# A change to a kernel

A Trainium2 kernel in raw Bass. Each change is traced through the code before it is run; then its result is given, and at the end why.

## The inputs

From the reference program:

~~~python
D_MODEL = 1024
BATCH = 1
SEQ = 256
DEPTH = 2
CTX_LEN = 256
GRID_W = 64
HEAD_DIM = 64
ROPE_THETA = 10000.0
EPS = 1e-6
NEG_INF = -1e30
D_FF = 2816
N_BRANCH = 4
BRANCH_W = 256
WA_Q_HEADS = 4
WA_KV_HEADS = 2
WA_WINDOW = 128
WA_BLOCK = 128
NA_HEADS = 4
NA_ROWS = 8
NA_COLS = 16
NA_QCOLS = 16
NA_KCOLS = 32
GA_Q_HEADS = 4
GA_KV_HEADS = 2
GA_BLOCK = 128
SSM_HEADS = 4
SSM_HEAD_DIM = 64
SSM_GROUPS = 2
SSM_STATE = 128
SSM_CONV = 5
SSM_CHUNK = 128
SSM_INNER = SSM_HEADS * SSM_HEAD_DIM
SSM_CONV_CH = SSM_INNER + 2 * SSM_GROUPS * SSM_STATE
IN_SIZES = (WA_Q_HEADS * HEAD_DIM, WA_KV_HEADS * HEAD_DIM, WA_KV_HEADS * HEAD_DIM,
            NA_HEADS * HEAD_DIM, NA_HEADS * HEAD_DIM, NA_HEADS * HEAD_DIM,
            GA_Q_HEADS * HEAD_DIM, GA_KV_HEADS * HEAD_DIM, GA_KV_HEADS * HEAD_DIM,
            SSM_INNER, SSM_CONV_CH, 2 * SSM_HEADS,
            N_BRANCH * D_MODEL)
kernel_name = 'hybrid_flow_backbone'
~~~

The reference program's inputs, by name, type and shape:

~~~text
x: float32 [1, 256, 1024]
c: float32 [1, 1024]
ctx: float32 [1, 256, 1024]
c_ctx: float32 [1024]
w_mod: float32 [2, 1024, 9216]
b_mod: float32 [2, 9216]
norm_ffn1: float32 [2, 1024]
ffn1_w_gate: float32 [2, 1024, 2816]
ffn1_w_up: float32 [2, 1024, 2816]
ffn1_w_down: float32 [2, 2816, 1024]
norm_mix: float32 [2, 1024]
w_in: float32 [2, 1024, 6920]
b_gate: float32 [2, 4096]
attn_sink: float32 [2, 4]
na_rpb: float32 [2, 4, 15, 31]
qk_norm_q: float32 [2, 64]
qk_norm_k: float32 [2, 64]
ssm_conv_w: float32 [2, 5, 768]
ssm_conv_b: float32 [2, 768]
ssm_dt_bias: float32 [2, 2, 4]
ssm_a_log: float32 [2, 2, 4]
ssm_d: float32 [2, 4]
ssm_norm: float32 [2, 256]
w_branch: float32 [2, 4, 256, 1024]
w_out: float32 [2, 1024, 1024]
norm_ffn2: float32 [2, 1024]
ffn2_w_gate: float32 [2, 1024, 2816]
ffn2_w_up: float32 [2, 1024, 2816]
ffn2_w_down: float32 [2, 2816, 1024]
final_norm: float32 [1024]
~~~

## The kernel

This version passes the check below. Parts that the changes do not touch are left out, as marked.

~~~python
from contextlib import ExitStack
import math
import numpy as np
import concourse.bass as bass
from concourse import mybir
F32 = mybir.dt.float32
F32R = mybir.dt.float32r
ALU = mybir.AluOpType
ACT = mybir.ActivationFunctionType
AX_X = mybir.AxisListType.X
P = 128
LAYERS = 2
D = 1024
DC = D // P
LAT, CTX = 256, 256
TOK = LAT + CTX
# ... lines 17 to 100 left out
    def done(self, ins, step=None):
        ins.then_inc(self.sem, self.by)
        self.count += self.by
        self.values[self.name, step] = self.count
    def mark(self, step):
        self.values[self.name, step] = self.count
    def wait(self, eng, step):
        eng.wait_ge(self.sem, self.values.get((self.name, step), self.by))
# ... lines 109 to 118 left out
GROUP = 4
MAC_GROUPS = [(0, chunk) for chunk in range(MOD_FIRST, MOD_CHUNKS, GROUP)] + [(1, chunk) for chunk in range(0, MOD_CHUNKS, GROUP)]
MAC_PHASES = {(0, 1): range(0, 14), (0, 2): range(14, 24), (1, 1): range(24, 32)}
def group_streams(g):
    l, chunk = MAC_GROUPS[g]
    return range(1) if l == LAYERS - 1 and chunk >= 5 * DC else range(2)
# ... lines 125 to 172 left out
def build(nc, values, x, c, ctx_tokens, c_ctx, w_mod, b_mod, norm_ffn1, ffn1_w_gate, ffn1_w_up, ffn1_w_down,
# ... lines 174 to 195 left out
    with ExitStack() as ctx:
        def sb(name, shape, dt=F32, where=ctx):
            return where.enter_context(nc.sbuf_tensor(name, shape, dt))
        def signal(name, by=1):
            return Signal(nc, ctx, name, values, by)
        X = sb("X", [P, DC, TOK])
# ... lines 202 to 218 left out
        spread_odd = sb("spread_odd", [P, 2, TOK])
        gstage = sb("gstage", [P, 2, TOK])
# ... lines 221 to 258 left out
            with ExitStack() as mixer:
                K = sb("K", [P, 14, TOK], F32, mixer)
                v_tok = sb("v_tok", [P, 4, 4 * P], F32, mixer)
                x_tok = sb("x_tok", [P, 4, 2 * P], F32, mixer)
                k_swap = sb("k_swap", [P, 2, TOK], F32, mixer)
            with ExitStack() as merge:
                y_hi = sb("y_hi", [P, 8, TOK], F32R, merge)
                y_lo = sb("y_lo", [P, 8, TOK], F32R, merge)
                more_gates = sb("more_gates", [P, 6, TOK], F32, merge)
        with ExitStack() as region:
            x_in = sb("x_in", [P, 4, D], F32, region)
            pack1 = sb("pack1", [P, LAYERS, P], F32, region)
            cond_in = sb("cond_in", [2 * DC, P], F32, region)
            pack2 = sb("pack2", [PACK2, LAYERS, P], F32, region)
            mod_late = [sb(f"mod_late{s}", [P, 2, TOK], F32, region) for s in range(3)]
        bias_rows = nc.dram_tensor("bias_rows", (LAYERS, 4, 2 * ROWS - 1, GRID_W, P), F32, kind="Internal").ap()
        last_gates = nc.dram_tensor("last_gates", (D,), F32, kind="Internal").ap()
        cum_rows = nc.dram_tensor("cum_rows", (LAYERS, 8, TOK), F32, kind="Internal").ap()
        gate_rows = nc.dram_tensor("gate_rows", (LAYERS, STORED, P, TOK), F32, kind="Internal").ap()
        bank = [ctx.enter_context(nc.psum_tensor(f"bank{b}", [P, TOK], F32)) for b in range(8)]
        def mod_rows(j):
            if 4 <= j < 8:
                return raw[j - 4][:, :, :].rearrange("p r c -> p (r c)").rearrange("p (k n) -> p k n", k=2)
            return (mod_early + [None] * 4 + wm + mod_late + wm[0:2])[j][:, :, :]
        def const(name):
            lo, hi = CONST_COLS[name]
            return cst[:, lo:hi]
        def chunk(c):
            return Q[:, QCHUNKS.index(c)] if c in QCHUNKS else K[:, KCHUNKS.index(c)]
        loaded = [ctx.enter_context(nc.semaphore(f"loaded{s}")) for s in range(SLOTS)]
        unit_done = ctx.enter_context(nc.semaphore("unit_done"))
        hi_made = ctx.enter_context(nc.semaphore("hi_made"))
        lo_made = ctx.enter_context(nc.semaphore("lo_made"))
        hi_used = ctx.enter_context(nc.semaphore("hi_used"))
        silu_done = ctx.enter_context(nc.semaphore("silu_done"))
        inner_made = ctx.enter_context(nc.semaphore("inner_made"))
        inner_hi_made = ctx.enter_context(nc.semaphore("inner_hi_made"))
        inner_lo_made = ctx.enter_context(nc.semaphore("inner_lo_made"))
        half_inner = signal("half_inner")
        half_hi = signal("half_hi")
        half_lo = signal("half_lo")
        added = ctx.enter_context(nc.semaphore("added"))
        mod_copied = ctx.enter_context(nc.semaphore("mod_copied"))
        wm_loaded = [signal(f"wm_loaded{s}", 16) for s in range(3)]
        mac_dve = signal("mac_dve")
# ... lines 304 to 309 stand in the diff
        start_loads = signal("start_loads", 16)
        const_loads = signal("const_loads", 16)
        cond_loads = signal("cond_loads", 16)
        pack_loads = signal("pack_loads", 16)
        layer_loads = signal("layer_loads", 16)
        bias_loads = signal("bias_loads", 16)
        rows_written = signal("rows_written", 16)
        out_stored = signal("out_stored", 16)
        gate_row_stored = signal("gate_row_stored", 16)
        row_loads = signal("row_loads", 16)
        res_turned = signal("res_turned")
        res_copied = ctx.enter_context(nc.semaphore("res_copied"))
        tokens_done = signal("tokens_done")
        gated = signal("gated")
        res_added = signal("res_added")
        res_squared = signal("res_squared")
        res_scaled = signal("res_scaled")
        res_root = signal("res_root")
        res_summed = signal("res_summed")
        res_inverse = signal("res_inverse")
        acts_finished = ctx.enter_context(nc.semaphore("acts_finished"))
        dves_finished = ctx.enter_context(nc.semaphore("dves_finished"))
        pe_start = signal("pe_start")
        start_copied = signal("start_copied")
        cond_ready = signal("cond_ready")
        vectors = signal("vectors")
        squares = signal("squares")
        summed = signal("summed")
        pooled = signal("pooled")
        sums = signal("sums")
        roots = signal("roots")
        normed = signal("normed")
        h_hi_made = signal("h_hi_made")
        h_made = signal("h_made")
        act_chain = signal("act_chain")
        dve_chain = signal("dve_chain")
        pool_chain = signal("pool_chain")
        projected = signal("projected")
        prep_done = signal("prep_done")
        prep_read = signal("prep_read")
        prepared = signal("prepared")
        act_read = signal("act_read")
        act_prepared = signal("act_prepared")
        conv_out = signal("conv_out")
# ... lines 354 to 418 left out
        spreads = (wa, spread_odd)
# ... lines 420 to 423 left out
        def last_gate(j):
            return (wa[:, 0, :], wa[:, 1, :], gstage[:, 0, :], gstage[:, 1, :])[j % 4]
# ... lines 426 to 455 left out
        inner_first = {}
        n_inner = 0
        for l in range(LAYERS):
            for ffn in (1, 2):
                for part, (_, n) in enumerate(PARTS):
                    inner_first[l, ffn, part] = n_inner
                    n_inner += n
        add_first = {}
        n_add = 0
        for l in range(LAYERS):
            for step in [(1, 0), (1, 1), (1, 2), "out", (2, 0), (2, 1), (2, 2)]:
                add_first[l, step] = n_add
                n_add += sweep_steps(l, step)
        COND_AT = 256 + 2 * PACK2
        def start_chunks(i):
            return (range(0, 2), range(2, 5), range(5, 8), ())[i]
        TURN_AT = 6
        def next_norm(l, name):
            if name == (1, 2):
                return (l, "mix"), TOK
            if name == "out":
                return (l, 2), tokens(l, "ffn2")
            if name == (2, 2):
                return ((l + 1, 1), TOK) if l + 1 < LAYERS else (None, 0)
            return None, 0
        n_roots = {next_norm(l, name)[0]: 3 * l + i for l in range(LAYERS) for i, name in enumerate([(1, 2), "out", (2, 2)])}
        def sum_bank(key, st):
            return bank[4 if key == (0, 1) and st == 1 else 6]
        def row_bank(i):
            return bank[4 + i % 2]
        RES_BANKS = [(0, 0, 4), (0, 1, 5), (1, 0, 7), (1, 1, 6)]
        def token_units(l, part):
            rows = PARTS[part][1]
            return [(first["down", l, 2, part] + j, j // (rows // 2), j % (rows // 2)) for j in range(rows)]
        scaled = (gstage, spread_odd)
        def half_cols(half):
            return slice(half * TOK, (half + 1) * TOK)
        def mod_col(chunk, st):
            return 2 * chunk + st
        def norm_vectors(key):
            return {1: 0, "mix": 1, 2: 2}[key[1]]
        def stream_cols(st):
            return slice(st * LAT, (st + 1) * LAT)
        def next_modulation(l, name, d):
# ... lines 500 to 506 stand in the diff
        mac_after, fold_after, gather_after, mac_slot = {}, {}, {}, {}
        for (l, ffn), groups in MAC_PHASES.items():
            u0 = first["up", l, ffn, 0]
            pace = (first["down", l, ffn, 2] - u0) / len(groups)
            for i, g in enumerate(groups):
                for h in range(DC // 2):
                    mac_slot[g, h] = (i * (DC // 2) + h) % 3
                    mac_after.setdefault(u0 + int(pace * (i + h / (DC // 2))), []).append((g, h))
                at_unit = u0 + int(pace * (i + 1)) + 2
                fold_after.setdefault(at_unit, []).append(g)
                for at_portion in PORTIONS:
                    if at_portion != (0, "in") and portion_group(*at_portion) == g:
                        gather_after[at_unit + 2] = at_portion
        @block.sync
        def _(sp):
            def columns(w, l, col, rows=None, row0=0):
                v = w[l].rearrange("(c p) n -> p c n", p=P)
                if rows is not None:
                    v = v[:, row0:row0 + rows, :]
                return v[:, :, bass.ds(col, P)]
            def load(u, i, per, *sources):
                unit = units[u]
                if u >= SLOTS or not isinstance(i, int):
                    old = units[u - SLOTS + per[0]]
                    if old.kind == "mod":
                        sp.wait_ge(unit_done, SLOTS + unit.slot + 1)
                    else:
                        sp.wait_ge(lo_made, old.product - per[1] + 1 + i * per[1])
                for rows, src in sources:
                    sp.dma_start(raw[unit.slot][:, rows[0]:rows[1], :], src).then_inc(loaded[unit.slot], 16)
            def stage(u0, n, source):
                for j in range(SLOTS):
                    load(u0 + j, 0, (0, 0), *source(j))
                turns = (n - SLOTS) // SLOTS
                if turns > 0:
                    with sp.Fori(1, turns + 1) as i:
                        for j in range(SLOTS):
                            load(u0 + j, i, (SLOTS, SLOTS), *source(i * SLOTS + j))
                for j in range(SLOTS * (turns + 1), n):
                    load(u0 + j, 0, (0, 0), *source(j))
            cond_loads.done(sp.dma_start(cond_in[0:DC, :], c.rearrange("a (r c) -> (a r) c", c=P)))
            cond_loads.done(sp.dma_start(cond_in[DC:2 * DC, :], c_ctx.rearrange("(r c) -> r c", c=P)), "all")
            for l in range(LAYERS):
                if l == 0:
# ... lines 551 to 623 left out
        def _(pe):
# ... lines 625 to 757 left out
                        psum, hi, lo = banks[which][:, cols], h_hi[:, k, cols], h_lo[:, k, cols]
                        if which > 0 and (st, k) == (0, 0):
                            pe.wait_ge(hi_made, units[u].product + 1)
                        pe.matmul(psum, w_hi[s][:, k, :], hi, start=(k == 0), stop=False)
                        mm = pe.matmul(psum, w_hi[s][:, k, :], lo, start=False, stop=False)
                        if k == DC - 1 and last:
                            mm.then_inc(hi_used, 1)
                        if which > 0 and (st, k) == (0, 0):
                            pe.wait_ge(lo_made, units[u].product + 1)
                        mm = pe.matmul(psum, w_lo[s][:, k, :], hi, start=False, stop=(k == DC - 1))
                        if k == DC - 1 and last:
                            mm.then_inc(unit_done, 1)
            def h_rhs(n):
                return lambda k: (h_hi[:, k, 0:n], h_lo[:, k, 0:n])
            def sum_squares(key, st):
                cols = stream_cols(st)
                (summed if key == (0, 1) else pooled).wait(pe, (key, DC - 2, st))
                pe.matmul(sum_bank(key, st)[:, cols], const("ones"), wb[:, 1, cols], start=True, stop=False)
                squares.wait(pe, (key, DC - 1, st))
                mm = pe.matmul(sum_bank(key, st)[:, cols], const("ones"), wa[:, (DC - 1) % 2, cols], start=False, stop=True)
                sums.done(mm, (key, st))
            def modulation(i, j):
                mod_loaded[4 * i + j].wait(pe, None)
                if j == 0 and i >= 2:
                    pe.wait_ge(mod_copied, i - 1)
                two = mod_rows(4 * i + j)
                for k in (2 * j, 2 * j + 1):
                    rows = slice(32 * (k % 4), 32 * (k % 4) + 32)
                    mm = pe.matmul(row_bank(i)[rows, :], cact[:, k, :], two[:, k % 2, :], start=(k < 4), stop=(k >= 4))
                mm.then_inc(unit_done, 1)
            def turn_modulation(i):
                pe.wait_ge(mod_copied, i + 1)
                for q in range(GROUP):
                    c = mod_col(4 * i + q, 0)
                    mm = pe.matmul(bank[7][:, c:c + 2], scores[:, i % 2, q * P:(q + 1) * P], const("pick2"), start=True, stop=True)
                mm.then_inc(mod_turned, 1)
            def run_on(times):
                for _ in range(times):
                    pe.matmul(bank[5][:, 0:2 * P], const("ident"), cst[:, 0:2 * P], start=True, stop=True)
            def gather_macs(u):
                at_portion = gather_after.get(u)
                if at_portion is None:
                    return
                l, portion = at_portion
                r0, r1 = PORTIONS[at_portion][0:2]
# ... lines 803 to 809 stand in the diff
                    part = mac_parts[:, 0:n, 4 * r0:4 * r1].rearrange("p s (c q) -> p c s q", q=4)[:, :, :, q]
                    mm = pe.matmul(into, const("pick32"), part, start=True, stop=True)
                mac_gathered.done(mm, at_portion)
            def up(l, ffn, part, n):
                u0, c0 = first["up", l, ffn, part], inner_first[l, ffn, part]
                for i in range(PARTS[part][1] // 2):
                    if part == 0 and i == 0:
                        for j in range(2):
                            pe.wait_ge(silu_done if j == 0 else inner_made, c0)
                        first_quad(u0, n, (l, ffn))
                        if by_tokens(l, (ffn, part)):
                            roots.wait(pe, ((l, ffn), 0))
                            turn_residual(3)
                        continue
                    for j in range(4):
                        if i > 0:
                            read = silu_done if j % 2 == 0 else inner_made
                            pe.wait_ge(read, i * 2 + (c0 + j // 2 - 1))
                        product(*at(u0, j, i), bank[j][:, 0:n], DC, h_rhs(n))
                        gather_macs(u0 + 4 * i + j)
            def between(l, name, d):
                key, n = next_norm(l, name)
                if key and (l, name) in HALVED and d == DC:
                    sum_squares(key, 0)
                if key and (l, name) not in HALVED and d == DC - 1:
                    sum_squares(key, 0)
            def turn_residual(i):
                t, half, b = RES_BANKS[i]
                for k in range(4):
                    mm = pe.transpose(bank[b][:, k * P:(k + 1) * P], X[:, 4 * half + k, t * P:(t + 1) * P], const("ident"))
                res_turned.done(mm, b)
            def down_by_tokens(l, part):
                rows = PARTS[part][1]
                last_part = part == len(PARTS) - 1
                before = inner_first[l, 2, part]
                if part == 0:
                    pe.wait_ge(res_copied, len(RES_BANKS))
                for u, half, a in token_units(l, part):
                    s = w_slot[units[u].product]
                    wide_hi, wide_lo = (w[s][:, :, :].rearrange("p r c -> p (r c)").rearrange("p (k n) -> p k n", k=2) for w in (w_hi, w_lo))
                    pe.wait_ge(hi_made, units[u].product + 1)
                    last = last_part and a == rows // 2 - 1
                    def hi_terms(t):
                        for k in range(2):
                            c = 2 * a + k
# ... lines 855 to 1145 left out
        def _(act):
# ... lines 1147 to 1155 left out
            def root(key, psum_signal, step, psum, dst, scale):
                psum_signal.wait(act, step)
                roots.done(act.activation(dst, psum, ACT.Sqrt, bias=eps_col[0:psum.shape[0], 0:1], scale=scale), key)
# ... lines 1159 to 1191 left out
                            if ends_in_halves(l, ffn, part, 4 * i + j):
                                half_inner.wait(act, (l, ffn, part))
                                half_hi.done(act.activation(inner_hi[:, 2 * i + 1, 0:LAT], wb[:, 1, 0:LAT], ACT.Copy), (l, ffn, part))
                                cols = slice(LAT, n)
                            act.wait_ge(inner_made, i * 2 + (c + 1))
                            act.activation(inner_hi[:, bass.ds(i * 2 + j // 2, 1), cols], wb[:, (j // 2) % 2:(j // 2) % 2 + 1, cols],
                                           ACT.Copy).then_inc(inner_hi_made, 1)
                        scale_rows(u0 + 4 * i + j)
                        if by_tokens(l, (ffn, part)) and part == 0 and 4 <= 4 * i + j <= 7:
                            copy_residual(4 * i + j - 4)
                for i in range(PARTS[part][1] // 2):
                    body(i)
            def copy_residual(at_bank):
                t, half, b = RES_BANKS[at_bank]
                res_turned.wait(act, b)
                act.activation(res[:, t, half_cols(half)], bank[b][:, :], ACT.Copy).then_inc(res_copied, 1)
            def square_tokens(t, half):
                res_added.wait(act, (t, half))
                res_squared.done(act.activation(wa[:, t, :], res[:, t, half_cols(half)], ACT.Square, accum_out=ssq[:, t, half:half + 1]), (t, half))
            def token_splits(l, part):
                last_part = part == len(PARTS) - 1
                for j, (u, half, a) in enumerate(token_units(l, part)):
                    if last_part and j == 0:
                        act.activation(early_root[:, 7:8], eps_col[:, 0:1], ACT.Sqrt)
                    split_hi(act, w_next[units[u].product])
                    if last_part and j in (4, 5):
                        square_tokens(j - 4, 0)
                if last_part:
                    for t in range(2):
                        square_tokens(t, 1)
                        res_summed.wait(act, t)
                        res_squared.wait(act, (t, 1))
                        res_root.done(act.activation(ssq[:, t, 1:2], ssq[:, t, 1:2], ACT.Sqrt, bias=ssq[:, t, 2:3], scale=1.0 / D), t)
                    for t in range(2):
                        res_inverse.wait(act, t)
                        res_scaled.wait(act, (t, 0))
                        act.activation(res[:, t, half_cols(0)], scaled[0][:, t, :], ACT.Identity, scale=ssq[:, t, 3:4]).then_inc(acts_finished, 1)
            def scale_rows(u):
                for g, h in mac_after.get(u, ()):
                    if 1 not in group_streams(g):
                        continue
                    slot = mac_slot[g, h]
                    wm_loaded[slot].wait(act, (g, h))
                    for k in (2 * h, 2 * h + 1):
# ... lines 1236 to 1242 stand in the diff
                            elif g > 0:
                                mac_pool.wait(act, (g - 1, DC - 1))
                            dst = mac_scratch(k)
                        mac_scaled.done(act.activation(dst, wm[slot][:, k % 2, :], ACT.Identity, scale=cact[:, k, 1:2]), (g, k))
            def copy_modulation(i):
                act.wait_ge(unit_done, first["mod"] + 4 * i + 4)
                if i >= 2:
                    act.wait_ge(mod_turned, i - 1)
                act.activation(scores[:, i % 2, :], row_bank(i)[:, :], ACT.Copy).then_inc(mod_copied, 1)
            def block_splits(l, name, u0):
                key, n = next_norm(l, name)
                halved = (l, name) in HALVED
                for d in range(sweep_steps(l, name)):
                    if key and d == 0:
                        act.activation(early_root[:, n_roots[key]:n_roots[key] + 1], eps_col[:, 0:1], ACT.Sqrt)
                    split_hi(act, w_next[units[u0 + d].product])
                    if units[u0 + d].product == narrow - 3:
                        split_hi(act, narrow)
                    if key:
                        act.wait_ge(added, add_first[l, name] + d + 1)
                        square(key, d % DC, d // DC)
                        if halved and d == sweep_steps(l, name) - 1:
                            n = units[u0 + d].product + 3
                            if n - 2 in quads:
                                split_hi(act, n)
                        if halved and d == DC:
                            norm_root(key, 0)
                        if halved and d >= DC:
                            norm_hi(key, d - DC, 0)
                    scale_rows(u0 + d)
            def prepare(l, step, i):
                if step == "square":
                    c = NORMED[i]
                    n = in_tokens(l, c)
                    projected.wait(act, (l, c))
                    if i >= 2:
                        prep_done.wait(act, (l, "qk", i - 2))
                    squares.done(act.activation(wa[:, i % 2, 0:n], chunk(c)[:, 0:n], ACT.Square), (l, "qk", i))
                elif step == "qk":
                    n = in_tokens(l, NORMED[i])
                    prep_done.wait(act, (l, "qk", i))
                    if i >= 1:
                        prepared.wait(act, (l, "qk", i - 1))
                    act_read.done(act.activation(rstd[:, 0:n], bank[5][:, 0:n], ACT.Sqrt, bias=eps_col[:, 0:1], scale=1.0 / HD), (l, "qk", i))
# ... lines 1287 to 1324 left out
            for l in range(LAYERS):
# ... lines 1326 to 1385 left out
                def open_gate(idx, written, psum):
                    k, d = idx // DC, idx % DC
                    act.wait_ge(unit_done, written + 1)
                    if idx < STORED:
                        if idx >= 2:
                            gates_stored[idx % 2].wait(act, (l, idx - 2))
                        dst = gstage[:, idx % 2, :]
                    else:
# ... lines 1394 to 1399 left out
                        dst = last_gate(d)
                    gate_open.done(act.activation(dst[:, 0:n], psum, ACT.Tanh, scale=0.5,
# ... lines 1402 to 1424 left out
                def decays(step, g, s):
                    st = s // 2
                    for hh in range(2):
# ... lines 1428 to 1430 left out
                        if s >= 2:
                            spread.wait(act, (l, g))
                            for r, dst in enumerate((decay_f, decay_b)):
                                decayed.done(act.activation(dst[hh][:, 0:LAT], spreads[hh][:, r, 0:LAT], ACT.Exp,
                                                            bias=tct[:, s % 2, 4 * r + h:4 * r + h + 1]), (l, one))
                        if not (last_layer and st == 1):
                            for r, dst in enumerate((decay_f, decay_b)):
                                decay_arg.wait(act, (l, one, r))
                                decayed.done(act.activation(dst[hh][:, st * LAT:(st + 1) * LAT],
# ... lines 1440 to 1519 left out
        def _(dve):
# ... lines 1521 to 1553 left out
                    norm_invert(key, st)
                    for k in range(DC + 1):
                        if k < DC:
                            norm_scale(key, k, st)
                        if k >= 1:
                            norm_lo(key, k - 1, st)
                        if quad == narrow and k == 2:
                            split_lo(dve, quad + 3)
            def up(l, ffn, part, n):
                u0, c0 = first["up", l, ffn, part], inner_first[l, ffn, part]
                n0 = units[u0].product
                def body(i):
                    straight = isinstance(i, int)
                    for j in range(4):
                        _, ii, per = at(u0, j, i)
                        c = c0 + j // 2
                        b = (j // 2) % 2
                        split_lo(dve, w_next[n0 + 4 * i + j])
                        if j % 2 == 1:
                            dve.wait_ge(unit_done, u0 + j + 1 + i * 4)
                            dve.wait_ge(silu_done, i * 2 + (c + 1))
                            if not (straight and c + 2 * i < 2):
                                dve.wait_ge(inner_lo_made, i * 2 + (c - 1))
                            cols = slice(0, n)
                            if ends_in_halves(l, ffn, part, 4 * i + j):
                                half_inner.done(dve.tensor_tensor(wb[:, 1, 0:LAT], bank[3][:, 0:LAT], wa[:, 1, 0:LAT], ALU.mult), (l, ffn, part))
                                cols = slice(LAT, n)
                            dve.tensor_tensor(wb[:, b, cols], bank[j][:, cols], wa[:, b, cols], ALU.mult).then_inc(inner_made, 1)
                            if ends_in_halves(l, ffn, part, 4 * i + j):
                                half_hi.wait(dve, (l, ffn, part))
                                half_lo.done(dve.tensor_tensor(inner_lo[:, 2 * i + 1, 0:LAT], wb[:, 1, 0:LAT],
                                                               inner_hi[:, 2 * i + 1, 0:LAT].bitcast(F32), ALU.subtract), (l, ffn, part))
                        if j % 2 == 1:
                            dve.wait_ge(inner_hi_made, i * 2 + (c + 1))
                            at_chunk = bass.ds(i * 2 + j // 2, 1)
                            dve.tensor_tensor(inner_lo[:, at_chunk, cols], wb[:, b:b + 1, cols],
                                              inner_hi[:, at_chunk, cols].bitcast(F32), ALU.subtract).then_inc(inner_lo_made, 1)
                        multiply_add(u0 + 4 * i + j)
                        fold_macs(u0 + 4 * i + j)
                for i in range(PARTS[part][1] // 2):
                    body(i)
                    if (l, ffn, part, i) == (0, 1, 0, 3):
                        modulation_vectors(0, "gate")
            def multiply_add(u):
# ... lines 1598 to 1607 stand in the diff
                            ins = dve.tensor_scalar(acc, row, cact[:, k, 0:1], None, ALU.mult)
                        else:
# ... lines 1610 to 1625 stand in the diff
                for d in range(sweep_steps(l, name)):
                    late = halved and DC < d < sweep_steps(l, name) - 1
                    narrow_end = key and not halved and d >= DC - 2
                    if not halved and not narrow_end:
                        split_lo(dve, w_next[units[u0 + d].product])
                    for args in next_modulation(l, name, d):
                        modulation_vectors(*args)
                    dve.wait_ge(unit_done, u0 + d + 1)
                    for st in [d // DC] if halved else streams(n):
                        ins = dve.scalar_tensor_tensor(out=X[:, d % DC, stream_cols(st)], in0=bank[4 + d % 2][:, stream_cols(st)],
                                                       scalar=gatev[:, gate_i, d % DC, st:st + 1],
                                                       in1=X[:, d % DC, stream_cols(st)], op0=ALU.mult, op1=ALU.add)
                    ins.then_inc(added, 1)
                    if halved and not late or narrow_end:
                        split_lo(dve, w_next[units[u0 + d].product])
                    if units[u0 + d].product == narrow - 3:
                        split_lo(dve, narrow)
                    if halved and d == DC:
                        norm_invert(key, 0)
                    if halved and d >= DC:
                        norm_scale(key, d - DC, 0)
                        if d > DC:
                            norm_lo(key, d - DC - 1, 0)
                    if late:
                        split_lo(dve, w_next[units[u0 + d].product])
                    multiply_add(u0 + d)
                    fold_macs(u0 + d)
                if halved:
                    norm_lo(key, DC - 1, 0)
            def tokens_ready(t, half):
                if (t, half) == (0, 0):
                    row_loads.wait(dve, "all")
                    dve.wait_ge(res_copied, len(RES_BANKS))
                if t == 0:
                    tokens_done.wait(dve, (t, half))
                else:
                    dve.wait_ge(unit_done, token_units(LAYERS - 1, 2)[4 * half + 3][0] + 1)
            def gate_tokens(t, half):
                tokens_ready(t, half)
                gated.done(dve.tensor_tensor(wb[:, t, :], bank[4 + 2 * t + half][:, :], gate_all[:, half_cols(half)], ALU.mult), (t, half))
            def add_tokens(t, half):
                part = res[:, t, half_cols(half)]
                gated.wait(dve, (t, half))
                res_added.done(dve.tensor_tensor(part, part, wb[:, t, :], ALU.add), (t, half))
# ... lines 1670 to 1704 left out
            def modulation_vectors(l, portion):
# ... lines 1706 to 1713 left out
                halves = group_streams(portion_group(l, portion)) if portion != "in" else range(2)
# ... lines 1715 to 1726 left out
            def prepare(l, step, i):
                if step in ("v", "rope", "x", "tok", "cum", "tot", "cumtok"):
                    prep_done.wait(dve, (l, step, i))
                if step == "conv":
# ... lines 1731 to 1734 left out
                    acc = wb[:, i % 2, 0:nn].rearrange("p (s t) -> p s t", t=LAT)
                    for j in range(CONV):
                        src = padded[i % 2][:, 0:nn // LAT, j:j + LAT]
                        w = vec2[:, l, V_CONVW + 6 * j + i:V_CONVW + 6 * j + i + 1]
                        if j == 0:
                            ins = dve.tensor_scalar(acc, src, w, None, ALU.mult)
                        else:
                            ins = dve.scalar_tensor_tensor(out=acc, in0=src, scalar=w, in1=acc, op0=ALU.mult, op1=ALU.add)
# ... lines 1743 to 1753 left out
                elif step == "rope":
# ... lines 1755 to 1757 left out
                    work = gstage[:, i % 2, 0:LAT]
# ... lines 1759 to 1791 left out
            for l in range(LAYERS):
# ... lines 1793 to 1830 left out
                def bound(t):
                    br, i, st, qt = tasks[t]
                    nk = TOK if st == 0 else CTX
                    for hh in range(2):
# ... lines 1835 to 1840 left out
                        link(dve.reduce_max(smax[:, s, 0:1], bank[hh][:, 0:nk], AX_X))
# ... lines 1842 to 1960 left out
                    if st == 1:
                        split_lo(dve, w_next[units[first["branch", l, DC - 1]].product])
                    cols = stream_cols(st)
                    h_hi_made.wait(dve, (l, "merged", DC - 1, st))
                    h_made.done(dve.tensor_tensor(h_lo[:, DC - 1, cols], Q[:, DC - 1, cols], h_hi[:, DC - 1, cols].bitcast(F32), ALU.subtract),
                                (l, "merged", DC - 1, st))
                if nq == LAT:
                    split_lo(dve, w_next[units[first["branch", l, DC - 1]].product])
                add_block(l, "out", first["out", l], nq, 1)
                n = tokens(l, "ffn2")
                norm_block((l, 2), range(1) if last_layer else range(1, 2), units[first["up", l, 2, 0]].product)
                for part in range(len(PARTS)):
                    up(l, 2, part, n)
                    if by_tokens(l, (2, part)):
                        token_block(l, part)
                    else:
                        add_block(l, (2, part), first["down", l, 2, part], n, 2)
        @block.gpsimd
        def _(pool):
            pool.memset(eps_col[:, :], EPS)
            pool.memset(tokf[:, :, :], 0.0)
            pool.memset(tokb[:, :, :], 0.0)
            cleared.done(pool.memset(cact[:, :, :], 0.0), "all")
            def write_bias_row(i):
                l, h = i // 4, i % 4
                row = na_rpb[l, h, NA_ROWS - ROWS, 0:1]
                src = bass.AP(row.tensor, row.offset, [[2 * NA_COLS - 1, 2 * ROWS - 1], [0, GRID_W], [1, P]])
                rows_written.done(pool.dma_start(bias_rows[l, h], src), "all")
            def accumulate(l, ffn):
                groups = MAC_PHASES[l, ffn]
                pairs = [(g, h) for g in groups for h in range(DC // 2)]
                if ffn == 2:
                    merged_last.wait(pool, (l, streams(tokens(l, "merge"))[-1]))
                def load(i):
                    g, h = pairs[i]
                    layer, chunk = MAC_GROUPS[g]
                    wm_loaded[i % 3].done(pool.dma_start(
                        wm[i % 3][:, :, :], w_mod[layer].rearrange("(k p) n -> p k n", p=P)[:, 2 * h:2 * h + 2, chunk * P:(chunk + GROUP) * P]), (g, h))
                if groups[0] == 0:
                    pool.wait_ge(mod_turned, MOD_FIRST // 4)
                else:
                    mac_dve.wait(pool, (groups[0] - 1, DC - 1))
                    mac_pool.wait(pool, (groups[0] - 1, DC - 1))
                for i in range(3):
# ... lines 2005 to 2011 stand in the diff
                            if k > 1:
                                mac_pool.wait(pool, (g, k - 1))
                            mac_scaled.wait(pool, (g, k))
                            mac_pool.done(pool.tensor_tensor(acc, acc, mac_scratch(k), ALU.add), (g, k))
                    if i + 3 < len(pairs):
                        if 1 in group_streams(g):
                            mac_scaled.wait(pool, (g, 2 * h + 1))
                        mac_dve.wait(pool, (g, 2 * h + 1))
                        load(i + 3)
                    if (l, ffn) == (0, 1) and i % 4 == 3 and 16 <= i < 48:
                        write_bias_row(i // 4 - 4)
            def small_loads(l):
                if l > 0:
                    y_made.wait(pool, (l - 1, 7))
                layer_loads.done(pool.dma_start(sink8[:, :], attn_sink[l:l + 1, :].to_broadcast([P, 4])))
                layer_loads.done(pool.dma_start(dtv[:, 0:1], ssm_dt_bias[l].rearrange("a (b o) -> (a b) o", o=1)))
                layer_loads.done(pool.dma_start(dtv[:, 1:2], ssm_a_log[l].rearrange("a (b o) -> (a b) o", o=1)))
                layer_loads.done(pool.dma_start(wdt_raw[:, :, :], w_in[l].rearrange("(c p) n -> p c n", p=P)[:, :, DT_COL:GATE_COL]), l)
            def neighbourhood_bias(l):
                const_loads.wait(pool, "all")
                if l == 0:
                    rows_written.wait(pool, "all")
                else:
                    merged_last.wait(pool, (l - 1, streams(tokens(l - 1, "merge"))[-1]))
                for h in range(4):
                    for qr in range(ROWS):
                        t, a = qr // 2, qr % 2
                        src = bass.AP(bias_rows.tensor, bias_rows[l, h, ROWS - 1 - qr, 0, NA_COLS - 1:NA_COLS].offset,
                                      [[P - 1, GRID_W], [GRID_W * P, ROWS], [1, GRID_W]])
                        bias_loads.done(pool.dma_start(
                            nbias[a * GRID_W:(a + 1) * GRID_W, h, t, :].rearrange("p (r c) -> p r c", r=ROWS), src), l)
                bias_loads.wait(pool, l)
                convolved.wait(pool, (l, 4))
                tiles = [(h, t) for h in range(4) for t in range(2)]
                for h, t in tiles:
                    pool_chain.done(pool.tensor_tensor(nbias[:, h, t, :], nbias[:, h, t, :], const("nvalid"), ALU.mult), (l, h, t))
                for h, t in tiles:
                    pool_chain.wait(pool, (l, h, t))
                    bias_ready.done(pool.tensor_tensor(nbias[:, h, t, :], nbias[:, h, t, :], const("nneg"), ALU.add), l)
            def mixer_transfers(l):
                n = tokens(l, "q")
                tasks = attention_tasks(l == LAYERS - 1)
                for i in (1, 0):
                    prepared.wait(pool, (l, "rope", ROTATED.index(SWAPPED[i])))
                    for rows in range(2):
# ... lines 2057 to 2079 left out
                for idx in range(STORED):
# ... lines 2081 to 2084 left out
                    gates_stored[idx % 2].done(pool.dma_start(gate_rows[l, idx, :, 0:n], gstage[:, idx % 2, 0:n]), (l, idx))
# ... lines 2086 to 2160 left out
~~~

## The check

Each version is built for the chip and then run in the instruction-level simulator with its race detector on. The run must end, and the outputs must be finite and agree with the reference within bounds. A version can fail by a data race, a semaphore race, a deadlock, NaN or inf, wrong values, a read of memory that it has not written, or a refusal by the build. The simulator fills memory that was never written with NaN and refuses most reads of bytes that still belong to an earlier tile. The race detector takes semaphore waits and drains, with what follows from them, as order. Queue order serves between TensorE's matmuls and transposes, except in the row-tile case below; on another engine it does not order a compute instruction's write after an earlier compute instruction's read, whatever the distance. It also counts as data races, when nothing orders them, two engines on one PSUM bank and 32-partition quadrant, reads included; two matmuls from different row tiles of one tiling mode into one bank and quadrant; and two Pool instructions in which different Q7 cores both read or both write the same 16 partitions, the cores being counted from each operand's start partition. A wait on an engine's compute instruction covers its earlier compute instructions. Most reads of SBUF or PSUM bytes last written under another tensor's name are refused, padding included.

## Change 1, to the kernel above

~~~diff
--- before.py
+++ after.py
@@ -304,6 +304,7 @@
         mac_pool = signal("mac_pool")
         mac_scaled = signal("mac_scaled")
         mac_folded = signal("mac_folded")
+        latent_folded = signal("latent_folded")
         mac_gathered = signal("mac_gathered")
         mod_turned = ctx.enter_context(nc.semaphore("mod_turned"))
         mod_loaded = [signal(f"mod_loaded{j}", 16) for j in range(MOD_FIRST)]
@@ -500,7 +501,7 @@
             if name == (1, 2) and d == TURN_AT:
                 return [(l, "rest")]
             return [(l + 1, "in")] if name == (2, 2) and d == TURN_AT and l + 1 < LAYERS else []
-        mac_acc = (gstage, spread_odd)
+        mac_acc = (gstage[:, 1, :], spread_odd[:, 1, :])
         def mac_scratch(k):
             return (scores[:, 0, :], scores[:, 1, :], probs[:, 0, :], probs[:, 1, :])[k % 4]
         mac_parts = probs_t[:, :, :].rearrange("p a b -> p (a b)")[:, 0:2 * 4 * MOD_CHUNKS].rearrange("p (s b) -> p s b", s=2)
@@ -803,7 +804,9 @@
                 g = portion_group(l, portion)
                 n = len(group_streams(g))
                 vectors.wait(pe, {(0, "gate"): (0, "in"), (0, "rest"): (0, "gate"), (1, "in"): (0, "rest"), (1, "rest"): (1, "in")}[at_portion])
-                mac_folded.wait(pe, g)
+                latent_folded.wait(pe, g)
+                if n == 2:
+                    mac_folded.wait(pe, g)
                 for q in range(4):
                     rows = slice(32 * q, 32 * q + 32)
                     into = bank[7][rows, 2 * r0:2 * r1].rearrange("p (c s) -> p c s", s=2)[:, :, 0:n]
@@ -1236,7 +1239,7 @@
                         if k == 0:
                             if g >= 2:
                                 mac_folded.wait(act, g - 2)
-                            dst = mac_acc[g % 2][:, 1, :]
+                            dst = mac_acc[g % 2]
                         else:
                             if k >= 5:
                                 mac_pool.wait(act, (g, k - 4))
@@ -1598,10 +1601,10 @@
                 for g, h in mac_after.get(u, ()):
                     l, chunk0 = MAC_GROUPS[g]
                     slot = mac_slot[g, h]
-                    acc = mac_acc[g % 2][:, 0, :]
+                    acc = bank[6][:, :]
                     wm_loaded[slot].wait(dve, (g, h))
-                    if h == 0 and g >= 2:
-                        mac_folded.wait(dve, g - 2)
+                    if h == 0 and g >= 1:
+                        latent_folded.wait(dve, g - 1)
                     for k in (2 * h, 2 * h + 1):
                         row = wm[slot][:, k % 2, :]
                         if k == 0:
@@ -1610,16 +1613,17 @@
                             mac_dve.wait(dve, (g, k - 1))
                             ins = dve.scalar_tensor_tensor(out=acc, in0=row, scalar=cact[:, k, 0:1], in1=acc, op0=ALU.mult, op1=ALU.add)
                         mac_dve.done(ins, (g, k))
+                    if h == DC // 2 - 1:
+                        mac_dve.wait(dve, (g, DC - 1))
+                        latent_folded.done(dve.reduce_sum(mac_parts[:, 0, 4 * chunk0:4 * (chunk0 + GROUP)], acc.rearrange("p (b r) -> p b r", r=32),
+                                                          AX_X, apply_transpose=True), g)
             def fold_macs(u):
                 for g in fold_after.get(u, ()):
                     at_block = 4 * MAC_GROUPS[g][1]
-                    n = len(group_streams(g))
-                    mac_dve.wait(dve, (g, DC - 1))
-                    if n == 2:
+                    if 1 in group_streams(g):
                         mac_pool.wait(dve, (g, DC - 1))
-                    mac_folded.done(dve.reduce_sum(mac_parts[:, 0:n, at_block:at_block + 4 * GROUP],
-                                                   mac_acc[g % 2][:, 0:n, :].rearrange("p s (b r) -> p s b r", r=32), AX_X,
-                                                   apply_transpose=True), g)
+                        mac_folded.done(dve.reduce_sum(mac_parts[:, 1, at_block:at_block + 4 * GROUP],
+                                                       mac_acc[g % 2].rearrange("p (b r) -> p b r", r=32), AX_X, apply_transpose=True), g)
             def add_block(l, name, u0, n, gate_i):
                 key, _ = next_norm(l, name)
                 halved = (l, name) in HALVED
@@ -2005,7 +2009,7 @@
                     load(i)
                 for i, (g, h) in enumerate(pairs):
                     if 1 in group_streams(g):
-                        acc = mac_acc[g % 2][:, 1, :]
+                        acc = mac_acc[g % 2]
                         for k in (2 * h, 2 * h + 1):
                             if k == 0:
                                 continue
~~~

### Trace

1. The hunks in order.
- New semaphore `latent_folded`, stepping by 1.
- `mac_acc` becomes two [P,512] slices, `gstage[:, 1, :]` and `spread_odd[:, 1, :]`.
- PE `gather_macs` waits on `latent_folded` for g, and on `mac_folded` only when n == 2.
- ACT `scale_rows` uses the new form of `mac_acc`.
- DVE `multiply_add` accumulates in `bank[6]`, waits for `latent_folded` of g-1, and reduces into `mac_parts[:, 0, ...]` after the last h.
- `fold_macs` folds stream 1 only.
- Pool `accumulate` indexes the new `mac_acc`.

2. Group numbering. `MAC_PHASES` ends at 32. Layer 1 gives 72/4 = 18 groups, so layer 0 gives 14 (g = 0..13) with first chunk 16. Layer 1, chunk 0 is g = 14, and chunk 40 is g = 24. Single-stream groups are therefore g = 24..31, exactly phase (1,1). Every g up to 23 has two streams, so `mac_folded` is recorded for each.

3. Context accumulator. For g = 2, ACT waits `mac_folded` 0 before writing `gstage[:, 1, :]`. Pool adds k = 1..7 into the same bytes, and the fold waits `mac_pool` (g,7). The old view `mac_acc[g % 2][:, 1, :]` named these same bytes. For g = 22 the wait is on 20, which exists. For g = 24 ACT returns at `if 1 not in group_streams(g)`, so no wait on a missing fold arises there. The dropped `mac_dve` wait in the fold protected only the stream 0 bytes, which have moved.

4. Operand legality. `tensor_scalar` reads `wm` in SBUF with a `cact` scalar and writes fp32 to PSUM. `scalar_tensor_tensor` has in0 in SBUF and in1 in PSUM, one PSUM tensor input; the Trainium skill's PSUM page allows VectorE that, along with 4-byte writes. All operands start at partition 0. The accumulator holds 4*128 = 512 fp32, one 2 KiB bank.

5. Reduction shape. The input is [P,512] viewed as [P,16,32], the output `mac_parts[:, 0, 4*chunk0:4*chunk0+16]` is [P,16] in SBUF. The previous fold also transposed 32-wide blocks and reduced the last axis, with an extra stream dimension. Its PSUM source is the new feature. VectorE reads PSUM in fp32; the Trainium skill does not say whether the transposing reduce is restricted there. That is a residual risk, with no printed line against it.

6. Order inside the DVE chain. g = 0: k = 0 writes with no earlier group. k = 1 waits `mac_dve` (0,0), and so on to k = 7. The reduce waits `mac_dve` (0,7), then increments `latent_folded` to 1. g = 1, k = 0 waits for value 1 before overwriting bank 6. g = 14 waits for 14 and g = 31 for 31. One bank suffices because the fold sits in the same call as h = 3, before any later group's h = 0. No cycle: the awaited reduce is always earlier on DVE and depends only on DVE results.

7. Does PE use bank 6 in a MAC phase? `up` writes `bank[j]`, j = 0..3. `add_block` reads `bank[4 + d % 2]`. `gather_macs` writes bank 7. `run_on` writes bank 5. `RES_BANKS` includes 6, but token blocks belong to the last layer's ffn 2, outside `MAC_PHASES`. The `banks` list of the first quad is left out; its four products feed an `up` that reads banks 0..3. The remaining user is `sum_bank`.

8. Phase start against the norm. `sum_squares` for key (0,1), st 0 writes bank 6, and ACT `root` reads it. DVE runs `norm_invert`, `norm_scale` and `norm_lo` before `up` and `multiply_add(u0)`. The inverse needs the root's output, so it must follow ACT's read; its wait line is left out. Key (0,1), st 1 is in bank 4. For (0,2) and (1,1), st 1 is also in bank 6, and `norm_block` with `range(1, 2)` inverts it before `up`. Mixer uses of bank 6 come before the (0,2) norm sums, themselves ordered before this point.

9. Phase end. Layer 0, phase (0,1): pace = (down2 - u0)/14, and the last h = 3 lands at u0 + int(pace*13.75), below down2. The reduce of g = 13 therefore precedes every part 2 residual add on DVE. PE's next write to bank 6 is `sum_squares` in `between`, at d = DC or DC-1 of part 2, after `squares.wait`. ACT's squares wait on `added`, a DVE increment after the reduce. A wait on an engine's compute instruction covers its earlier compute instructions, so PE is ordered behind the bank's last read. The same holds for 10 groups in (0,2) and 8 in (1,1). No bank conflict is found.

10. Gather. For a two-stream g, PE waits both `latent_folded` and `mac_folded`, covering `mac_parts` rows 0 and 1 for all earlier groups too. For layer 1 "rest", whose last group is single-stream, n = 1 and only row 0 is read; `latent_folded` covers it. Both increments precede the gather point, at_unit + 2, on DVE, and do not wait on that gather.

11. Does the earlier fold overwrite `mac_parts` before PE has read it? Within a layer columns are disjoint: g = 0 writes 64:80, g = 13 writes 272:288. Layer 1 reuses 0:288 from g = 14 on. Layer 0 "rest" is gathered around down2 + 4 of phase (0,1), and `modulation_vectors` takes it at d = 6, long before ffn 2. For mixer uses of `probs_t`, the (0,2) norm chain separates them from the g = 14 fold.

12. Slot reuse. Pool waits `mac_dve` (g, 2h+1) before reloading a `wm` slot, and that still marks the last read of `wm`. The reduce reads only bank 6. Other uses of `mac_folded` in omitted lines, such as for g = 31, cannot be judged; stream 0 no longer occupies `gstage` or `spread_odd`, so that particular protection is not needed for it.

13. Semaphore race: `latent_folded` is incremented only by DVE, in order, and waited at recorded counts. Nothing clears it in printed lines.

14. Weighing: the riskiest access is DVE's use of `bank[6]` beside the norm sums. The norm inversion before `up` closes the start, and the `added` to `squares` chain closes the end. The transposing reduce from PSUM and the hidden quad banks remain small doubts. The forecast is a pass.

Verdict before the run: it passes the check (chance of passing: 80 in 100).

### Result

The version passed the check. It also gave the right result on a Trainium2 chip.

## Why change 1 passed

A near version deadlocked:

~~~text
DeadlockException: Deadlock detected!
simulate(): machine quiescent with 24 timeline(s) still parked — deadlock:
  core 0 I-108: parked on SemWait { wait: SyncWait { sync_type: semaphore, id: 106, ant_name: Some("lo_made"), wait_mode: sem_ge_reg, wait_value: None, wait_reg: Some("SP_tmp_85") }, receive_overhead_ns: 0 }
  core 0 I-14827: parked on SemWait { wait: SyncWait { sync_type: semaphore, id: 109, ant_name: Some("inner_made"), wait_mode: sem_ge_imm, wait_value: Some(3), wait_reg: None }, receive_overhead_ns: 8 }
[cut]
~~~

From that version to this one (the hunks that bear on the fault; 4 others are left out):

~~~diff
--- before.py
+++ after.py
@@ -305,4 +305,5 @@
         mac_scaled = signal("mac_scaled")
         mac_folded = signal("mac_folded")
+        latent_folded = signal("latent_folded")
         mac_gathered = signal("mac_gathered")
         mod_turned = ctx.enter_context(nc.semaphore("mod_turned"))
@@ -1600,8 +1602,8 @@
                     l, chunk0 = MAC_GROUPS[g]
                     slot = mac_slot[g, h]
-                    acc = lat_acc
+                    acc = bank[6][:, :]
                     wm_loaded[slot].wait(dve, (g, h))
                     if h == 0 and g >= 1:
-                        mac_folded.wait(dve, g - 1)
+                        latent_folded.wait(dve, g - 1)
                     for k in (2 * h, 2 * h + 1):
                         row = wm[slot][:, k % 2, :]
@@ -1612,15 +1614,15 @@
                             ins = dve.scalar_tensor_tensor(out=acc, in0=row, scalar=cact[:, k, 0:1], in1=acc, op0=ALU.mult, op1=ALU.add)
                         mac_dve.done(ins, (g, k))
+                    if h == DC // 2 - 1:
+                        mac_dve.wait(dve, (g, DC - 1))
+                        latent_folded.done(dve.reduce_sum(mac_parts[:, 0, 4 * chunk0:4 * (chunk0 + GROUP)], acc.rearrange("p (b r) -> p b r", r=32),
+                                                          AX_X, apply_transpose=True), g)
             def fold_macs(u):
                 for g in fold_after.get(u, ()):
                     at_block = 4 * MAC_GROUPS[g][1]
-                    n = len(group_streams(g))
-                    mac_dve.wait(dve, (g, DC - 1))
-                    mac_folded.done(dve.reduce_sum(mac_parts[:, 0, at_block:at_block + 4 * GROUP],
-                                                   lat_acc.rearrange("p (b r) -> p b r", r=32), AX_X, apply_transpose=True), g)
-                    if n == 2:
+                    if 1 in group_streams(g):
                         mac_pool.wait(dve, (g, DC - 1))
                         mac_folded.done(dve.reduce_sum(mac_parts[:, 1, at_block:at_block + 4 * GROUP],
-                                                       mac_acc[g % 2][:, 1, :].rearrange("p (b r) -> p b r", r=32), AX_X, apply_transpose=True), g)
+                                                       mac_acc[g % 2].rearrange("p (b r) -> p b r", r=32), AX_X, apply_transpose=True), g)
             def add_block(l, name, u0, n, gate_i):
                 key, _ = next_norm(l, name)
~~~

The single accumulator `bank[6][:, :]` makes each group wait for the previous group's fold before its first product. DVE issues both, so the fold must come earlier in DVE's own stream. Here `if h == DC // 2 - 1:` puts the reduce and `latent_folded.done` in the same `multiply_add` call as the group's last product, before `latent_folded.wait(dve, g - 1)` of the next group.

The near version waited `mac_folded.wait(dve, g - 1)` but folded in `fold_macs`, scheduled at `u0 + int(pace * (i + 1)) + 2`. The next group's h = 0 falls at `u0 + int(pace * (i + 1))`, two units earlier. DVE therefore stopped on an increment that stood behind the wait in its own queue.

The message fits: `inner_made` never reached 3. With 22 inner chunks (44 up units) and, likely, two sweeps of 8 before the last part, pace is 60/14, so g = 1 begins at u0 + 4. By then two `inner_made` increments are out. The parked `lo_made` wait is likely SP's load (register `SP_tmp_85`), starved of DVE's splits. DVE's own wait is not among the uncut lines. The rule, an engine cannot pass a wait whose only increment it issues later, comes from the code's order.

The trace in hindsight. The forecast was right. Step 6 decided it: "the fold sits in the same call as h = 3, before any later group's h = 0". It holds: the wait before g = 1 needs value 1, before g = 14 value 14, before g = 31 value 31, each already issued. The trace did not set this against `fold_after`, whose issue point behind the next group's start is what broke the near version.

One detail of step 9 is false: PE's first write to `bank[6]` in `sum_squares` comes before `squares.wait`, after the wait on `pooled` (or `summed`) for `DC - 2`; only the second matmul follows `squares.wait`. The lines that signal `pooled` are left out, so the order at the phase end rests on them, and the check found no race there.

Step 5's doubt about the transposing reduce from PSUM is settled by the check and by the right result on the chip. Step 7 guessed at the left-out `banks` list, step 8 leaned on a left-out wait in the norm inversion, and step 11 on an unprinted chain for `probs_t`. The check found no race there.

To carry over. When two alternating accumulators become one and the next group's start waits on the previous group's fold, compare the issue points of fold and wait on the engine that issues both. A fold scheduled even a couple of units after the next start deadlocks.
